# A change to a kernel

A Trainium2 kernel in raw Bass. Each change is traced through the code before it is run; then its result is given, and at the end why.

## The inputs

From the reference program:

~~~python
D_MODEL = 1024
BATCH = 1
SEQ = 256
DEPTH = 2
N_MIXERS = 2
N_MLA_LAYERS = (DEPTH + 1) // 2
N_DIL_LAYERS = DEPTH // 2
MLA_HEADS = 16
MLA_NOPE = 64
MLA_ROPE = 32
MLA_QK = MLA_NOPE + MLA_ROPE
MLA_V = 64
Q_LORA = 3 * D_MODEL // 8
KV_LORA = D_MODEL // 4
MLA_IN = Q_LORA + KV_LORA + MLA_ROPE
ROPE_THETA = 10000.0
Q_BLOCK = 128
DIL_GROUPS = ((128, 1), (512, 4), (2048, 16))
N_DIL_GROUPS = len(DIL_GROUPS)
DIL_HEADS = 16
DIL_HEAD_DIM = 64
DIL_IN = N_DIL_GROUPS * 3 * DIL_HEADS * DIL_HEAD_DIM
N_BUCKETS = 32
MAX_DISTANCE = 1024
D_FF = 4 * D_MODEL
N_MOD = 6
EPS = 1e-6
DEPTH_2 = 1
CHUNK = 64
MIX_WIDTH = D_MODEL
LRU_WIDTH = MIX_WIDTH // 2
LRU_BLOCKS = 8
LRU_BLOCK = LRU_WIDTH // LRU_BLOCKS
CONV_WIDTH = 4
LRU_C = 8.0
ATT_WIDTH = MIX_WIDTH - LRU_WIDTH
ATT_HEADS = 8
ATT_HEAD_DIM = ATT_WIDTH // ATT_HEADS
LEFT_CHUNKS = 8
BAND_CHUNKS = LEFT_CHUNKS + 1
REL_CLIP = 128
MEM_LEN = 256
MEM_HEADS = 4
MEM_HEAD_DIM = D_MODEL // MEM_HEADS
PEER_HEADS = 8
N_KEYS = 128
def setup_inputs(seed=0):
    out = dict(first_inputs(seed))
    for name, value in second_inputs(seed + 1).items():
        if name != "x":
            out[name + "_2"] = value
    return out
def setup_inputs(seed=0):
    import zlib
    import numpy as np
    out = dict(_drawn_inputs(seed))
    spreads = {}
    factors = {'norm_mix': 4.784,
     'mla_g_qa': 8.0,
     'mla_g_kva': 3.97,
     'mla_g_q': 8.0,
     'mla_g_k': 8.0,
     'dil_g_q': 8.0,
     'dil_g_k': 8.0,
     'rel_bias': 2.779,
     'conv_b_2': 2.688,
     'gate_a_b_2': 8.0,
     'gate_x_b_2': 8.0,
     'norm_grp_a_2': 3.547,
     'norm_grp_b_2': 3.643,
     'norm_cross_2': 8.0,
     'norm_mem_2': 8.0,
     'norm_ffn_2': 23.756,
     'norm_final_2': 7.937}
    for name, (base, spread) in spreads.items():
        noise = np.random.default_rng([zlib.crc32(name.encode()), seed]).standard_normal(out[name].shape)
        drawn = base * np.exp(spread * noise) if base else spread * noise
        out[name] = jnp.asarray(drawn.astype(out[name].dtype))
    for name, factor in factors.items():
        out[name] = (out[name] * factor).astype(out[name].dtype)
    return out
~~~

## The kernel

This version passes the check below. Parts that the changes do not touch are left out, as marked.

~~~python
from collections import deque
from contextlib import ExitStack
from itertools import chain
import numpy as np
import concourse.bass as bass
from concourse import mybir
ALU = mybir.AluOpType
ACT = mybir.ActivationFunctionType
F32 = mybir.dt.float32
I32 = mybir.dt.int32
U32 = mybir.dt.uint32
AX = mybir.AxisListType
# ... lines 13 to 44 left out
    def wait_ge(self, sem, value):
        if value > self.known.get(id(sem), 0):
            self.known[id(sem)] = value
            self.e.wait_ge(sem, value)
# ... lines 49 to 57 left out
PE_ADA = (0, 1, 3, 5)
# ... lines 59 to 88 left out
    beside = {3: ("conv", 0), 4: ("conv", 1), 5: ("conv", 2), 6: ("conv", 3), 8: ("gates", 0), 9: ("lam", 0),
              10: ("decay", 0), 12: ("scan", 0)}
# ... lines 91 to 145 left out
    quads, sums, gathered, last = 0, [], 0, -9
# ... lines 147 to 151 left out
        sums = []
# ... lines 153 to 224 left out
PLAN = []
def plan():
    out = []
    def add(name, n, cols=1024, first=0):
        out.extend((name, first + i, cols) for i in range(n))
    add("mla_w_in", 8, 672)
    for kind, i in MLA_ORDER:
# ... lines 232 to 239 left out
    for kind, i, j in DIL_ORDER:
        if kind in ("dil_v", "dil_qk", "dil_w_o"):
# ... lines 242 to 244 left out
    for kind, name, blk in MIX_ORDER + CROSS_ORDER:
# ... lines 246 to 251 left out
PLAN = plan()
UNIT_OF = {(name, blk): u for u, (name, blk, _) in enumerate(PLAN)}
AHEAD = NSPLIT - 1
def buffers(nc, ctx):
    b = Bufs()
    count = [0]
    def sb(name, cols, dt=F32, where=ctx):
        count[0] += 1
        return where.enter_context(nc.sbuf_tensor(f"{name}_{count[0]}", [128, cols], dt))[:]
    def pair(name, cols, where):
        return [sb(name + "h", cols, F32R, where), sb(name + "l", cols, F32R, where)]
    b.xT = sb("xT", 2048)
    b.xs3 = b.xT.rearrange("p (k t) -> p k t", k=8)
# ... lines 265 to 269 left out
    b.mod = sb("mod", 96)
    b.col = sb("col", 64)
    b.lt = b.col[:, 32:60].rearrange("p (z n) -> p z n", z=7)
    b.psum = ctx.enter_context(nc.psum_tensor("psum", [128, 8, 512], F32))
# ... lines 274 to 279 left out
    m.hh = pair("mla_h", 2048, s)
# ... lines 281 to 317 left out
    m.ring = m.na[:, 0:1024]
    s.close()
    b.mlp = []
    for layer in range(2):
        s = ExitStack()
        m = Bufs()
        m.hh = pair("mlp_h", 2048, s)
        m.sq = sb("mlp_sq", 2048, where=s)
        m.tmp = sb("mlp_tmp", 768, where=s)
        m.h1 = pair("h1", 8192, s)
        m.rbf = sb("rb", 1024, where=s)
# ... lines 329 to 334 left out
    m.hh = pair("dil_h", 2048, s)
    m.qk = sb("qk", 2 * 6 * 256, where=s).rearrange("p (b z t) -> p b z t", b=2, z=6)
    with ExitStack() as values:
        m.vtf = sb("vt", 8 * 768, where=values)
# ... lines 339 to 341 left out
    m.work = sb("work", 2048, where=s)
    m.st = sb("dst", 64, where=s).rearrange("p (t s h) -> p t s h", t=2, s=2)
# ... lines 344 to 348 left out
        m.key = sb("key", 64, where=early)
# ... lines 350 to 352 left out
    sq = [sb("head_squares", 512, where=s) for _ in range(3)]
    m.hsq, m.hrq = [sq[0], sq[2], sq[2]], [sq[1], sq[0], sq[1]]
    s.close()
# ... lines 356 to 369 stand in the diff
    m.B2f = sb("B2", 4096, where=s)
    m.B2 = m.B2f.rearrange("p (h t n) -> p h t n", h=8, t=2)
    m.xp = sb("xp", 1040, where=s).rearrange("p (c t) -> p c t", c=4)
    for name in ("ge", "q2", "k2", "xc", "ra", "ia", "La"):
# ... lines 374 to 386 left out
        else:
# ... lines 388 to 393 stand in the diff
    m.y = pair("y", 2048, s)
# ... lines 395 to 397 left out
    m.hh = pair("cross_h", 2048, s)
    m.sq = sb("cross_sq", 2048, where=s)
    m.tmp = sb("cross_tmp", 768, where=s)
    m.ring = sb("cross_ring", 1024, where=s)
    m.qM = sb("qM", 2048, where=s).rearrange("p (k t) -> p k t", k=8)
    m.work = sb("cross_work", 3072, where=s)
# ... lines 404 to 411 left out
    m.sq, m.skTf, m.tmp = tail[0][:, 0:2048], tail[1][:, 0:2048], tail[4][:, 0:768]
# ... lines 413 to 451 left out
def vc(b, name, i, n=1):
    a, m = VEC[name]
    return b.vec[:, a + i:a + i + n]
def sp(pair, k, n=256, a=0, w=None):
    return [x[:, k * n + a:k * n + a + (n - a if w is None else w)] for x in pair]
# ... lines 457 to 460 left out
def tensor_program(e, b, S, at):
# ... lines 462 to 464 left out
    ident, ones, blk = cc(b, "ident"), cc(b, "ones"), cc(b, "blk")
    def take(*name):
        i, sem, key = free.popleft()
        if sem is not None:
            pe.wait_ge(sem, at[key])
        at[("bank",) + name] = i
        return b.psum[:, i, :]
    def give(*name, sem, key):
        free.append((at[("bank",) + name], sem, key))
    def mm(o, l, r, start, stop, mark=None, loose=False):
        i = e.matmul(o, l, r, start=start, stop=stop, skip_group_check=loose)
        if mark:
            i.then_inc(S.pe, 1)
            n[0] += 1
            at[mark] = n[0]
    def mm3(o, l, r, start, stop, unit=False, loose=False):
        e.matmul(o, l[0], r[0], start=start, stop=False, skip_group_check=loose)
        e.matmul(o, l[0], r[1], start=False, stop=False, skip_group_check=loose)
        i = e.matmul(o, l[1], r[0], start=False, stop=stop, skip_group_check=loose)
        if unit:
            i.then_inc(S.unit, 1)
    def tr(o, i, mark=None):
# ... lines 487 to 491 left out
    def weights(name, blk_):
        u = UNIT_OF[name, blk_]
        pe.wait_ge(S.lo, u + 1)
        return u % NSPLIT
    def wsp(j, a, m):
        return [b.wh[j][:, a:a + m], b.wl[j][:, a:a + m]]
    def phase(name):
        at["phase", "pe", name] = n[0]
    def opening(tag, name, src, src_at, out_sem, first=0):
        ps = take(tag, 0)
# ... lines 502 to 508 left out
        give(tag, 0, sem=out_sem, key=(tag, "out", 0))
    def project(tag, name, m, src, src_at, out_sem, first=0, after=None):
        for c in range(m // 128):
            if not after and c < 2:
                if c == 0:
                    opening(tag, name, src, src_at, out_sem, first)
                continue
            if c % 2 == 0:
                ps = take(tag, c // 2)
            j = weights(name, first + c)
            for k in range(8):
                if c == 0:
                    sem, key = src_at(k)
                    pe.wait_ge(sem, at[key])
                z = (c % 2) * 256
                mm3(ps[:, z:z + 256], wsp(j, k * 128, 128), sp(src, k), k == 0, k == 7, unit=k == 7)
            if c % 2:
                give(tag, c // 2, sem=out_sem, key=(tag, "out", c // 2))
            if after:
                after(c)
    def tok_units(tag, name, first, src, src_at, width, out_sem):
        ps = take(tag)
# ... lines 531 to 539 left out
        give(tag, sem=out_sem, key=(tag, "out"))
    def to_feature(tag, src3, nk, width, out_sem, src_at):
        for c0 in range(0, nk, 2):
            m = min(2, nk - c0)
            ps = take(tag, c0)
            sem, key = src_at
# ... lines 546 to 552 left out
    def norm_sums(tag, nk, sq):
        q3 = sq.rearrange("p (k t) -> p k t", k=nk)
        ps = take(tag, "sum")
# ... lines 556 to 558 left out
        give(tag, "sum", sem=S.act, key=(tag, "ms"))
    def square_sums(tag, c2, ring):
        if c2 == 0:
            take(tag, "total")
        ps = b.psum[:, at["bank", tag, "total"], :]
        pe.wait_ge(S.act, at[tag, "square", c2])
        r = ring[:, (c2 % 2) * 512:(c2 % 2) * 512 + 512]
        for j in range(2):
            mm(ps[:, 0:256], ones, r[:, j * 256:j * 256 + 256], c2 == 0 and j == 0, c2 == 3 and j == 1,
# ... lines 568 to 581 stand in the diff
        if c % 2 == 0:
            take(tag, c // 2)
        ps = b.psum[:, at["bank", tag, c // 2], :]
        j = weights(name, c)
        for k in range(8):
            sem, key = src_at(k)
            pe.wait_ge(sem, at[key])
            z = (c % 2) * 256
            mm3(ps[:, z:z + 256], wsp(j, k * 128, 128), sp(src, k), k == 0, k == 7, unit=k == 7)
        if c % 2:
            give(tag, c // 2, sem=out_sem, key=(tag, "out", c // 2))
    def token_unit(tag, name, c, src, src_at, out_sem):
        c2, h = c // 2, c % 2
        if h == 0:
            take(tag, c2)
        ps = b.psum[:, at["bank", tag, c2], :]
        j = weights(name, c)
        for t in range(2):
            for k in range(4):
                sem, key = src_at(4 * h + k)
# ... lines 602 to 606 left out
    def rows_unit(tag, name, k, x, first, last):
# ... lines 608 to 611 left out
        for c in range(8):
            o = b.psum[:, at["bank", tag, c // 2], (c % 2) * 256:(c % 2) * 256 + 256]
            w, done = wsp(j, c * 128, 128), last and c % 2 == 1
# ... lines 615 to 665 left out
    def mla():
# ... lines 667 to 684 left out
        def turn_row(o, i, mark=None):
# ... lines 686 to 782 left out
            give("mod col", g, sem=S.dve, key=("mod", "out", g))
# ... lines 784 to 824 left out
        ps = take("n0", "sum")
# ... lines 826 to 847 left out
        for kind, i in MLA_ORDER:
# ... lines 849 to 858 left out
            elif kind == "modrow":
                give("mod", i, sem=S.act, key=("mod", "row", i))
# ... lines 861 to 874 left out
        for c2 in range(4):
            square_sums("mla_o", c2, m.ring)
    def mlp(layer, norm):
# ... lines 878 to 898 stand in the diff
        yield
# ... lines 900 to 923 left out
    def dilated():
# ... lines 925 to 987 left out
        def rows(i):
# ... lines 989 to 993 left out
            for c in range(8):
                o = b.psum[:, at["bank", "dil_o", c // 2], (c % 2) * 256:(c % 2) * 256 + 256]
                w, x = wsp(j, c * 128, 128), m.o[:, i]
                first, last = i == 0 and c % 2 == 0, i == 7 and c % 2 == 1
# ... lines 998 to 1004 left out
        for kind, i, z in DIL_ORDER:
# ... lines 1006 to 1027 left out
        for c2 in range(4):
            give("dil_o", c2, sem=S.dve, key=("dil_o", "out", c2))
            square_sums("dil_o", c2, m.work)
    def mixer2():
        m = b.mix
        phase("mix")
        def memory():
            yield
            yield
            yield
# ... lines 1038 to 1044 stand in the diff
                ps = take("gate", c)
                pe.wait_ge(S.dve, at["conv", c])
                pe.wait_ge(S.gates, 16)
                mm(ps[:, 0:256], m.gw[:, c, :], m.xc[:, c, :], True, True)
                mm(ps[:, 256:512], m.gw[:, 4 + c, :], m.xc[:, c, :], True, True, mark=("gates", c))
# ... lines 1050 to 1056 stand in the diff
            r0 = (h % 2) * 64
            for t in range(2):
                mm(ps[:, t * 256:t * 256 + 256], m.q2[r0:r0 + 64, h // 2, t * 128:t * 128 + 128],
                   m.k2[r0:r0 + 64, h // 2, :], True, True, mark=mark if t else None)
        work = m.work.rearrange("p (z b n) -> p z b n", z=2, b=3)
        step = attention_steps("chunk", 8, scores, lambda h, kb: m.v2[:, kb, h * 64:h * 64 + 64], 64, work[:, 1],
                               work[:, 0], S.act)
        side = memory()
        squares = {"ya": m.xcf, "yb": m.work[:, 0:1024]}
# ... lines 1066 to 1072 stand in the diff
                    feature_unit("mk", name, i, m.memT, mem_at, S.act)
                elif name == "w_mem_v":
                    token_unit("mv", name, i, m.memT, mem_at, S.act)
                else:
                    pe.wait_ge(S.dve, at["ya" if i < 4 else "yb", "lo", i % 4])
# ... lines 1078 to 1086 left out
    def cross():
# ... lines 1088 to 1090 left out
        src_at = lambda k: (S.pool if k % 2 else S.dve, ("n5", "lo", k))
        def scores(h, ps, mark):
            pe.wait_ge(S.act, at["mq", "out", h])
# ... lines 1094 to 1101 left out
        work = m.work.rearrange("p (z b n) -> p z b n", z=2, b=3)
        step = attention_steps("mem", 4, scores, values, 256, work[:, 1], work[:, 0], S.dve)
        for kind, name, i in CROSS_ORDER:
# ... lines 1105 to 1116 left out
        for c2 in range(4):
            square_sums("mo", c2, m.ring)
    def peer():
        m = b.peer
        phase("peer")
        src_at = lambda k: (S.pool if k % 2 else S.dve, ("n6", "lo", k))
        for kind, i, x in PEER_ORDER:
# ... lines 1124 to 1160 left out
        acc = [[take("acc", t, h) for h in range(2)] for t in range(2)]
# ... lines 1162 to 1180 left out
def scalar_program(e, b, S, at, d):
    ac = Engine(e)
    n = [0]
    nhi = [0]
    eps = cc(b, "eps")
    def act(o, i, f, mark=None, **kw):
        e.activation(o, i, f, **kw).then_inc(S.act, 1)
        n[0] += 1
        if mark:
            at[mark] = n[0]
        return n[0]
# ... lines 1192 to 1198 left out
    def unit(name, blk):
        u = UNIT_OF[name, blk]
        ahead(u)
        return u
    def bank(*name):
        return b.psum[:, at[("bank",) + name], :]
# ... lines 1205 to 1209 left out
    def rsqrt(tag, src, scale, x, y):
        act(x, src, ACT.Identity, scale=scale, bias=eps, mark=(tag, "ms"))
        ac.wait_ge(S.act, n[0])
        act(y, x, ACT.Abs_reciprocal_sqrt, mark=(tag, "rs0"))
# ... lines 1214 to 1220 left out
    def norm_high(tag, nk, dst, sq):
        for k in range(nk):
            z = slice(k * 256, k * 256 + 256)
            ac.wait_ge(S.dve, at[tag, "scaled", k])
            act(dst[0][:, z], sq[:, z], ACT.Copy, mark=(tag, "hi", k))
    def square(tag, c2, ring, after):
        ac.wait_ge(S.dve, at[after])
        if c2 >= 2:
            ac.wait_ge(S.pe, at[tag, "squares", c2 - 2])
        r = ring[:, (c2 % 2) * 512:(c2 % 2) * 512 + 512]
# ... lines 1231 to 1243 stand in the diff
            z = slice(k * 256, k * 256 + 256)
            ac.wait_ge(S.dve, at[tag, "scaled", k])
            if shift is None:
# ... lines 1247 to 1257 stand in the diff
    def attention_steps(tag, nh, scale, biased, sbuf, ptb, st, per, out):
        def step(i):
            if i < nh:
                src = sbuf[:, i % 3, :] if biased else bank(tag, "s", i)
# ... lines 1262 to 1273 left out
    def mla():
# ... lines 1275 to 1281 left out
        act(m.ccol, m.ccol, ACT.Silu, mark="c col")
# ... lines 1283 to 1285 left out
        act(b.cond, b.cond, ACT.Silu, mark=("cond",))
        ac.wait_ge(S.dve, at["angles"])
        act(m.trig, m.trig, ACT.Sin, mark=("trig",))
# ... lines 1289 to 1391 left out
        for kind, i in MLA_ORDER:
# ... lines 1393 to 1402 left out
            elif kind in ("qT", "kT"):
                ac.wait_ge(S.pe, at[kind, "turned", i])
                act((m.qT if kind == "qT" else m.kT)[0:96, i:i + 2, :],
                    bank(kind, i)[0:96].rearrange("p (c t) -> p c t", c=2), ACT.Copy,
                    scale=vc(b, "g_q" if kind == "qT" else "g_k", 0)[0:96, :], mark=(kind, "out", i))
            elif kind == "modrow":
                ac.wait_ge(S.pe, at["mod", 4 * i + 3])
                ac.wait_ge(S.pe, at["mod", "col", i - 2] if i >= 2 else at["ada", "col", PE_ADA[-1]])
# ... lines 1411 to 1420 left out
        for c2 in range(4):
            square("mla_o", c2, m.ring, ("mla_o", "out", c2))
    def mlp(layer, norm, sums):
        m, tag = b.mlp[layer], f"mlp{layer}"
        phase(tag)
        _, shift = shift_gain(b, layer, 3)
        norm_x(norm, sums, shift, m.hh, m.sq, m.tmp)
        for c in range(32):
            u = unit("mlp_w1", 32 * layer + c)
            if c % 2:
                c2 = c // 2
                r = m.rb[:, c2 % 2, :]
                ac.wait_ge(S.unit, u + 1)
                if c2 >= 2:
                    ac.wait_ge(S.dve, at[(tag, 1), "h1", c2 - 2])
# ... lines 1436 to 1450 stand in the diff
        def step(i):
# ... lines 1452 to 1486 left out
        for kind, i, z in DIL_ORDER:
# ... lines 1488 to 1525 left out
            elif kind == "root square":
                ac.wait_ge(S.act, at["root", i, z])
# ... lines 1528 to 1536 left out
        for c2 in range(4):
            square("dil_o", c2, m.work, ("dil_o", "out", c2))
# ... lines 1539 to 1545 stand in the diff
                ac.wait_ge(S.act, n[0])
                act(m.iaf, m.mt[:, t, :], ACT.Square, scale=1.0 / 32, accum_out=m.sm[:, t:t + 1])
# ... lines 1548 to 1553 left out
            for c in range(0, 8, 2):
                ac.wait_ge(S.pe, at[("memT", c), "turned", 0])
                for k in range(2):
                    act(m.memT[0][:, (c + k) * 256:(c + k) * 256 + 256],
                        bank(("memT", c), 0)[:, k * 256:k * 256 + 256], ACT.Copy, scale=vc(b, "memn", c + k),
                        mark=(("memT", c), "hi"))
                yield
# ... lines 1561 to 1572 stand in the diff
            ac.wait_ge(S.pe, at[mark])
            act(m.at[:, c2 * 512:c2 * 512 + 512], bank("chunk", "o", c2), ACT.Copy, mark=("chunk", "out", c2))
        work = m.work.rearrange("p (z b n) -> p z b n", z=2, b=3)
        step = attention_steps("chunk", 8, 1.0, True, work[:, 0], work[:, 1], m.st, 4, attended)
        side = memory()
        src = {"ya": m.Laf, "yb": m.at}
        sq = {"ya": m.xcf, "yb": m.work[:, 0:1024]}
# ... lines 1580 to 1591 stand in the diff
                        mark=("mk", "out", i // 2))
# ... lines 1593 to 1623 left out
        for c2 in range(4):
# ... lines 1625 to 1629 left out
    def cross():
        m, x = b.cross, b.mix
        phase("cross")
        work = m.work.rearrange("p (z b n) -> p z b n", z=2, b=3)
        step = attention_steps("mem", 4, 1.0 / 16, False, work[:, 0], work[:, 1], m.st, 1,
                               lambda c2, mark: split_out("mem", c2, x.memT, mark))
        for kind, name, i in CROSS_ORDER:
# ... lines 1637 to 1648 left out
        for c2 in range(4):
# ... lines 1650 to 1656 left out
        for kind, i, x in PEER_ORDER:
# ... lines 1658 to 1727 left out
def vector_program(e, b, S, at):
    ve = Engine(e)
    n = [0]
    nlo = [0]
    def op(i, mark=None):
# ... lines 1733 to 1737 left out
    def own():
        ve.wait_ge(S.dve, n[0])
    def tt(o, x, y, f, mark=None):
        return op(e.tensor_tensor(o, x, y, f), mark)
# ... lines 1742 to 1745 left out
    def stt(o, x, s, y, f0, f1, mark=None):
        return op(e.scalar_tensor_tensor(out=o, in0=x, scalar=s, in1=y, op0=f0, op1=f1), mark)
    def ttr(o, x, y, f0, f1, init, acc, mark=None):
        return op(e.tensor_tensor_reduce(out=o, in0=x, in1=y, scale=1.0, scalar=init, op0=f0, op1=f1, accum_out=acc),
                  mark)
    def cp(o, x, mark=None):
        return op(e.tensor_copy(o, x), mark)
    def red(o, x, f, mark=None):
        return op(e.tensor_reduce(o, x, AX.X, f), mark)
    def recip(o, x, mark=None):
# ... lines 1756 to 1763 left out
    def unit(name, blk):
        u = UNIT_OF[name, blk]
        ahead(u)
        return u
    def bank(*name):
        return b.psum[:, at[("bank",) + name], :]
# ... lines 1770 to 1793 left out
    def tick(every=1):
        ticks[0] += 1
        if ticks[0] % every == 0:
            next(mods, None)
    def mod_until(first):
        while groups[0] <= first:
            next(mods)
    def rsqrt(tag, x, y, o):
        ve.wait_ge(S.act, at[tag, "rs0"])
        tt(o, y, y, ALU.mult)
        own()
        if (tag, "mean") in at:
            ve.wait_ge(S.act, at[tag, "mean"])
# ... lines 1807 to 1812 stand in the diff
        own()
        s3, q3 = (x.rearrange("p (k t) -> p k t", k=nk) for x in (src, sq))
# ... lines 1815 to 1817 left out
    def norm_split(tag, nk, gain, shift, dst, sq):
        def low(k):
            z = slice(k * 256, k * 256 + 256)
            ve.wait_ge(S.act, at[tag, "hi", k])
# ... lines 1822 to 1832 left out
    def norm_x(tag, gain, shift, dst, sq, tmp, beside=None):
        def low(k):
            z = slice(k * 256, k * 256 + 256)
            if shift is None and k % 2:
                return
            ve.wait_ge(S.act, at[tag, "hi", k])
            if shift is None:
                tt(dst[1][:, z], sq[:, z], dst[0][:, z].bitcast(F32), ALU.subtract, mark=(tag, "lo", k))
            else:
                stt(dst[1][:, z], sq[:, z], shift(k), dst[0][:, z].bitcast(F32), ALU.add, ALU.subtract,
                    mark=(tag, "lo", k))
        rsqrt(tag, tmp[:, 256:512], tmp[:, 512:768], tmp[:, 0:256])
        if beside:
            ahead(beside)
        own()
        for k in range(8):
            z = slice(k * 256, k * 256 + 256)
            stt(sq[:, z], b.xT[:, z], gain(k), tmp[:, 0:256], ALU.mult, ALU.mult, mark=(tag, "scaled", k))
            if k:
                low(k - 1)
        low(7)
    def modulated(layer, part, gain):
        first = 48 * layer + 8 * (part + 1)
        o = b.col[:, 8 * (2 * layer + (part > 0)):8 * (2 * layer + (part > 0)) + 8]
        own()
# ... lines 1858 to 1876 stand in the diff
                ve.wait_ge(S.pe, at[tag, "done", c // 2])
            else:
                ve.wait_ge(S.unit, u + 1)
            xs, y = b.xT[:, c * 256:c * 256 + 256], bank(tag, c // 2)[:, (c % 2) * 256:(c % 2) * 256 + 256]
# ... lines 1881 to 1884 left out
    def split_out(tag, c2, dst):
        z = slice(c2 * 512, c2 * 512 + 512)
        ve.wait_ge(S.act, at[tag, "o hi", c2])
# ... lines 1888 to 1915 left out
    def mla():
# ... lines 1917 to 1966 left out
        rs = m.ntmp[:, 0:256]
# ... lines 1968 to 2071 left out
        for kind, i in MLA_ORDER:
# ... lines 2073 to 2090 left out
            elif kind == "modcol":
                ve.wait_ge(S.pe, at["mod", "col", i])
# ... lines 2093 to 2104 left out
    def mlp(layer, norm, every, last):
        m, tag = b.mlp[layer], f"mlp{layer}"
        phase(tag)
        gain, shift = modulated(layer, 3, vc(b, "norm_mlp", 8 * layer, 8))
        norm_x(norm, gain, shift, m.hh, m.sq, m.tmp)
        for c in range(32):
            unit("mlp_w1", 32 * layer + c)
            if c % 2:
                c2 = c // 2
                r, q, z = m.rb[:, c2 % 2, :], m.sb2[:, c2 % 2, :], slice(c2 * 512, c2 * 512 + 512)
                ve.wait_ge(S.act, at[(tag, 1), "out", c2])
                tt(q, r, r, ALU.mult)
                own()
# ... lines 2118 to 2143 stand in the diff
        ve.wait_ge(S.act, at["lam exp",])
        ts(lt[:, 2], lt[:, 1], 2.0, None, ALU.add)
# ... lines 2146 to 2168 left out
    def bias(t):
# ... lines 2170 to 2189 left out
        def compare(gq):
            pq = m.pF[:, 64 + t * 128:64 + t * 128 + 128].unsqueeze(1).broadcast_to([128, 4, 128])
# ... lines 2192 to 2205 left out
    def dilated():
# ... lines 2207 to 2210 left out
        gain, shift = modulated(1, 0, vc(b, "norm_mix", 8, 8))
# ... lines 2212 to 2266 left out
        for kind, i, z in DIL_ORDER:
# ... lines 2268 to 2284 left out
        for c in range(8):
            if c < 6:
                ve.wait_ge(S.pe, at["dil_o", "done", c // 2])
            else:
                ve.wait_ge(S.unit, u + 1)
            xs = b.xT[:, c * 256:c * 256 + 256]
            stt(xs, bank("dil_o", c // 2)[:, (c % 2) * 256:(c % 2) * 256 + 256], b.mod[:, 64 + c:65 + c], xs, ALU.mult,
                ALU.add, mark=("dil_o", "out", c // 2))
# ... lines 2293 to 2299 stand in the diff
            rsqrt("mem", m.sm[:, 4:6], m.sm[:, 6:8], m.sm[:, 2:4])
# ... lines 2301 to 2305 left out
            for c in range(0, 8, 2):
                ve.wait_ge(S.act, at[("memT", c), "hi"])
                for k in range(2):
                    z = slice((c + k) * 256, (c + k) * 256 + 256)
# ... lines 2310 to 2317 stand in the diff
                own()
                stt(m.xc[:, c, :], m.xp[:, c, j:j + 256], vc(b, "conv_w", 4 * j + c), m.xc[:, c, :], ALU.mult,
# ... lines 2320 to 2325 left out
        work = m.work.rearrange("p (z b n) -> p z b n", z=2, b=3)
        step = attention_steps("chunk", 8, 1.0, m.B2, work[:, 0], m.st, 4, None)
# ... lines 2328 to 2334 stand in the diff
                conv(i)
# ... lines 2336 to 2348 left out
            elif kind == "scan":
                ve.wait_ge(S.act, at["mult",])
                tt(m.iaf, m.iaf, m.xcf, ALU.mult)
                own()
# ... lines 2353 to 2359 stand in the diff
            elif kind == "tail":
                x = 0 if name == "ya" else 1
                src, sq = (m.Laf, m.xcf) if name == "ya" else (m.at, m.work[:, 0:1024])
                norm_scaled(name, src, 4, sq, m.sq[:, 768 * x:768 * x + 768])
            elif kind == "split":
                x, gain = (0, "grp_a") if name == "ya" else (1, "grp_b")
# ... lines 2366 to 2368 left out
    def cross():
        m, x = b.cross, b.mix
        phase("cross")
        work = m.work.rearrange("p (z b n) -> p z b n", z=2, b=3)
        step = attention_steps("mem", 4, 1.0 / 16, None, work[:, 0], m.st, 1, lambda c2: split_out("mem", c2, x.memT))
        for kind, name, i in CROSS_ORDER:
# ... lines 2375 to 2422 left out
    def peer():
# ... lines 2424 to 2427 left out
        for kind, i, x in PEER_ORDER:
# ... lines 2429 to 2474 left out
        def coef_low(i):
            ve.wait_ge(S.act, at["coef hi", i])
# ... lines 2477 to 2484 left out
        ve.wait_ge(S.act, at["final square",])
# ... lines 2486 to 2494 left out
                    mark=("final", t))
# ... lines 2496 to 2502 stand in the diff
def pool_program(e, b, S, at, d):
    po = Engine(e)
    n = [0]
    def tt(o, x, y, f, mark):
        e.tensor_tensor(o, x, y, f).then_inc(S.pool, 1)
        n[0] += 1
        at[mark] = n[0]
    def phase(name):
        at["phase", "pool", name] = n[0]
        po.wait_ge(S.pe, at["phase", "pe", name])
        po.wait_ge(S.act, at["phase", "act", name])
        po.wait_ge(S.dve, at["phase", "dve", name])
    def modulation():
        i = 0
        for first, count in MOD_GROUPS:
            for c in range(count + 2):
                if c < count:
                    if i >= 2:
                        po.wait_ge(S.dve, at["ada", i - 2])
# ... lines 2522 to 2529 left out
    def tick(count, every=1):
        for _ in range(count):
            ticks[0] += 1
            if ticks[0] % every == 0:
                next(mods, None)
    def mod_until(first):
        while groups[0] <= first:
            next(mods)
    def lows(tag, m):
        for k in range(1, 8, 2):
            z = slice(k * 256, k * 256 + 256)
            po.wait_ge(S.act, at[tag, "hi", k])
            tt(m.hh[1][:, z], m.sq[:, z], m.hh[0][:, z].bitcast(F32), ALU.subtract, (tag, "lo", k))
    def mla():
# ... lines 2544 to 2546 left out
        po.wait_ge(S.early[15], 16)
        piece(0)
        piece(1)
        for kind, i in MLA_ORDER:
            if kind == "mod":
                po.wait_ge(S.pe, at["mod", i])
# ... lines 2553 to 2556 left out
    def dilated():
# ... lines 2558 to 2562 left out
        tick(sum(kind == "tick" for kind, i, z in DIL_ORDER))
        mod_until(80)
# ... lines 2565 to 2574 stand in the diff
        e.dma_start(m.skTf, d["skT"]).then_inc(S.skT, 16)
        lows("n6", m)
        iota = cc(b, "iota")
        for q in range(64):
            o1, o2 = m.one[2 * (q // 32) + q % 2]
            po.wait_ge(S.dve, at["selT", q // 32])
            if q % 32 >= 2:
                po.wait_ge(S.pe, at["one", "mm", q - 2])
# ... lines 2583 to 2588 left out
        po.wait_ge(S.unit, UNIT_OF["ev", 0])
        e.dma_start(m.nf, d["norm_final"]).then_inc(S.norm_final, 16)
    mla()
    phase("mlp0")
# ... lines 2593 to 2599 stand in the diff
    phase("cross")
    lows("n5", b.cross)
    peer()
def sync_program(e, b, S, at, d, out):
    sy = Engine(e)
    def weights(u):
        name, blk, cols = PLAN[u]
        if u >= NRAW:
            sy.wait_ge(S.lo, u - NRAW + 1)
        e.dma_start(b.raw[u % NRAW][:, 0:cols], d[name][blk][:, 0:cols]).then_inc(S.raw[u % NRAW], 16)
    def early(i):
        j, h = divmod(i, 2)
        src = d["ada_k"][2 * PE_ADA.index(j) + h] if j in PE_ADA else d["ada_w"][j if h else 8 + j]
        e.dma_start(b.mla.first[:, i * 1024:(i + 1) * 1024], src).then_inc(S.early[i], 16)
    e.dma_start(b.xT, d["xT"]).then_inc(S.c_x, 16)
# ... lines 2615 to 2632 left out
def semaphores(nc, ctx):
    S = Sems()
    def sem(name):
        return ctx.enter_context(nc.semaphore("s_" + name))
    S.pe, S.act, S.dve, S.pool = sem("pe"), sem("act"), sem("dve"), sem("pool")
    S.hi, S.lo, S.unit = sem("hi"), sem("lo"), sem("unit")
    S.raw = [sem(f"raw{i}") for i in range(NRAW)]
    S.early = [sem(f"early{i}") for i in range(16)]
    S.ak = [sem(f"ada_piece{i}") for i in range(2)]
    S.c_col = sem("c_col")
    S.ada = [sem(f"ada{i}") for i in range(2)]
    S.c_con, S.c_vec, S.c_x, S.c_cond, S.c_mem = sem("con"), sem("vec"), sem("x"), sem("cond"), sem("mem")
    S.pos_col, S.pos_rows, S.tables, S.mask = sem("pos_col"), sem("pos_rows"), sem("tables"), sem("mask")
    S.rb, S.gates, S.skT, S.norm_final, S.out = (sem("rb"), sem("gates"), sem("skT"), sem("norm_final"), sem("out"))
# ... lines 2647 to 2649 left out
    b, S, at = buffers(nc, ctx), semaphores(nc, ctx), Marks()
# ... lines 2651 to 2655 left out
    at.counting = False
# ... lines 2657 to 2673 left out
TOK = np.array([r + 4 * s + 16 * l for r in range(4) for s in range(4) for l in range(16)])
def constants():
    con = np.zeros((128, NCON), np.float32)
    def put(name, a):
        at, n = CON[name]
# ... lines 2679 to 2685 left out
    seq, lows = bucket_order()
# ... lines 2687 to 2689 left out
    put("lo", np.tile(low, 4)[:, None])
# ... lines 2691 to 2701 left out
def bucket_order():
    first = list(range(8)) + [15, 27, 50, 91, 166, 305, 559]
    first = list(range(9)) + [15, 27, 50, 91, 166, 305, 559]
    seq, lows = [], []
# ... lines 2706 to 2712 left out
def stationary(w, cols=128):
    k, n = w.shape
    return np.ascontiguousarray(w.reshape(k // 128, 128, n // cols, cols).transpose(2, 1, 0, 3)).reshape(
        n // cols, 128, -1)
# ... lines 2717 to 2719 left out
def lay_out(i):
# ... lines 2721 to 2726 left out
    a["ada_k"] = np.ascontiguousarray(w.reshape(2, 4, 128, -1, 256).transpose(3, 0, 2, 1, 4)).reshape(-1, 128, 1024)
# ... lines 2728 to 2734 stand in the diff
    a["mla_w_o"] = np.ascontiguousarray(i["mla_w_o"][0]).reshape(8, 128, 1024)
# ... lines 2736 to 2755 left out
        at, n = VEC[name]
        vec[:c.shape[0], at:at + n] = c
    for name, src in [("norm_mix", "norm_mix"), ("norm_mlp", "norm_mlp"), ("ada_b", "ada_b"),
                      ("g_qa", "mla_g_qa"), ("g_kva", "mla_g_kva"), ("norm_mix_2", "norm_mix_2"),
                      ("conv_w", "conv_w_2"), ("conv_b", "conv_b_2"), ("gate_a_b", "gate_a_b_2"),
                      ("gate_x_b", "gate_x_b_2"), ("lam", "lru_lambda_2"), ("grp_a", "norm_grp_a_2"),
                      ("grp_b", "norm_grp_b_2"), ("cross", "norm_cross_2"), ("memn", "norm_mem_2"),
                      ("ffn", "norm_ffn_2")]:
# ... lines 2764 to 2770 left out
    xp = i["x"][0][TOK]
# ... lines 2772 to 2817 left out
~~~

## The check

Each version is built for the chip and then run in the instruction-level simulator with its race detector on. The run must end, and the outputs must be finite and agree with the reference within bounds. A version can fail by a data race, a semaphore race, a deadlock, NaN or inf, wrong values, a read of memory that it has not written, or a refusal by the build. The simulator fills memory that was never written with NaN and refuses most reads of bytes that still belong to an earlier tile.

## Change 1, to the kernel above

~~~diff
--- before.py
+++ after.py
@@ -356,14 +356,15 @@
     lent.close()
     keep = ExitStack()
     m = b.mix = Bufs()
+    m.memx = sb("memx", 2048, where=keep)
+    m.ring = sb("mix_ring", 1024, where=keep)
+    m.hh = pair("mix_h", 2048, keep)
     m.memT = pair("memT", 2048, keep)
-    m.memx = sb("memx", 2048, where=keep)
     m.mt = m.memx.rearrange("p (t n) -> p t n", t=2)
     m.kM = m.memx.rearrange("p (k t) -> p k t", k=8)
     m.vM = sb("vM", 2048, where=keep).rearrange("p (t n) -> p t n", t=2)
     s = ExitStack()
     m.sq = sb("mix_sq", 2048, where=s)
-    m.hh = pair("mix_h", 2048, s)
     m.tmp = sb("mix_tmp", 768, where=s)
     m.gwf = sb("gw", 1024, where=s)
     m.gw = m.gwf.rearrange("p (z n) -> p z n", z=8)
@@ -388,6 +389,7 @@
             m.Laf, m.La = flat, flat.rearrange("p (c t) -> p c t", c=4)
     m.v2 = sb("v2", 1024, where=s).rearrange("p (t n) -> p t n", t=2)
     m.sm = sb("sm", 8, where=s)
+    m.rc = sb("rc", 2, where=s)
     m.at = sb("at", 1024, where=s)
     m.work = sb("mix_work", 3072, where=s)
     m.st = sb("mst", 64, where=s).rearrange("p (s h t) -> p s h t", s=4, h=8)
@@ -568,14 +570,24 @@
                mark=(tag, "squares", c2) if j else None)
         if c2 == 3:
             give(tag, "total", sem=S.act, key=(tag, "ms"))
-    def residual(tag, name, src, src_at, ring):
-        def after(c):
-            if c >= 2 and c % 2 == 0:
-                square_sums(tag, c // 2 - 1, ring)
-        project(tag, name, 1024, src, src_at, S.dve, after=after)
-        square_sums(tag, 3, ring)
+    def tile_sum(tag, k, ring):
+        if k == 0:
+            take(tag, "total")
+        ps = b.psum[:, at["bank", tag, "total"], :]
+        pe.wait_ge(S.act, at[tag, "square", k])
+        mm(ps[:, 0:256], ones, ring[:, (k % 4) * 256:(k % 4) * 256 + 256], k == 0, k == 7, mark=(tag, "squares", k),
+           loose=True)
+        if k == 7:
+            give(tag, "total", sem=S.act, key=(tag, "ms"))
+    def root_columns(tag, rs):
+        ps = take(tag, "roots")
+        pe.wait_ge(S.dve, at[tag, "root"])
+        for t in range(2):
+            mm(ps[:, t:t + 1], rs[:, t * 128:t * 128 + 128], ident[:, 0:1], True, True,
+               mark=(tag, "roots") if t else None)
+        give(tag, "roots", sem=S.dve, key=(tag, "root columns"))
     def feature_unit(tag, name, c, src, src_at, out_sem):
-        if c < 2 and tag in ("in2", "mq", "pq"):
+        if c < 2 and tag in ("mq", "pq"):
             if c == 0:
                 opening(tag, name, src, src_at, out_sem)
             return
@@ -878,21 +890,22 @@
         m, tag = b.mlp[layer], f"mlp{layer}"
         phase(tag)
         project((tag, 1), "mlp_w1", 4096, m.hh, lambda k: (S.dve, (norm, "lo", k)), S.act, first=32 * layer)
-        acc = [take(tag, 2, i) for i in range(4)]
-        for s in range(32):
-            j = weights("mlp_w2", 32 * layer + s)
-            pe.wait_ge(S.dve, at[(tag, 1), "h1", s // 2])
-            for c in range(8):
-                o, w, h = acc[c // 2][:, (c % 2) * 256:(c % 2) * 256 + 256], wsp(j, c * 128, 128), sp(m.h1, s)
-                if s == 31 and c in (1, 3, 5):
-                    mm(o, w[0], h[0], False, False, loose=True)
-                    mm(o, w[0], h[1], False, False, loose=True)
-                    mm(o, w[1], h[0], False, True, loose=True, mark=((tag, 2), "done", c // 2))
-                else:
-                    mm3(o, w, h, s == 0 and c % 2 == 0, s == 31 and c == 7, unit=c == 7, loose=True)
-        for c2 in range(4):
-            give(tag, 2, c2, sem=S.dve, key=((tag, 2), "out", c2))
-            square_sums((tag, 2), c2, m.rbf)
+        for c in range(8):
+            if c % 2 == 0:
+                take(tag, 2, c // 2)
+            o = b.psum[:, at["bank", tag, 2, c // 2], (c % 2) * 256:(c % 2) * 256 + 256]
+            for q in range(4):
+                j = weights("mlp_w2", 32 * layer + 4 * c + q)
+                for k in range(8):
+                    pe.wait_ge(S.dve, at[(tag, 1), "h1", 4 * q + k // 2])
+                    mm3(o, wsp(j, k * 128, 128), sp(m.h1, 8 * q + k), q == 0 and k == 0, q == 3 and k == 7,
+                        unit=k == 7, loose=True)
+                if c and q == 1:
+                    tile_sum((tag, 2), c - 1, m.rbf)
+            if c % 2:
+                give(tag, 2, c // 2, sem=S.dve, key=((tag, 2), "out", c))
+        if layer == 0:
+            tile_sum((tag, 2), 7, m.rbf)
     def bias(t):
         m = b.dil
         tabs = m.tabs.rearrange("p v x (k e h) -> p v x k e h", k=4, e=3)
@@ -1038,7 +1051,7 @@
             for c in range(0, 8, 2):
                 to_feature(("memT", c), m.mt[:, :, c * 128:], 2, 128, S.dve, (S.dve, ("mem", "scaled")))
                 yield
-        src_at = lambda k: (S.pool if k % 2 else S.dve, ("n4", "lo", k))
+        src_at = lambda k: (S.dve, ("n4", "lo", k))
         mem_at = lambda k: (S.dve, (("memT", k & ~1), "out", 0))
         def gates():
             for c in range(4):
@@ -1050,7 +1063,7 @@
                 give("gate", c, sem=S.act, key=("sigmoids", c))
         def scores(h, ps, mark):
             if h == 0:
-                pe.wait_ge(S.act, at["in2", "out", 7])
+                pe.wait_ge(S.pool, at["in2", "scaled", 7])
                 pe.wait_ge(S.dve, at["B2"])
             if h == 2:
                 pe.wait_ge(S.act, at["v2", "out", 1])
@@ -1066,7 +1079,11 @@
         for kind, name, i in MIX_ORDER:
             if kind == "unit":
                 if name == "w_in_2":
-                    feature_unit("in2", name, i, m.hh, src_at, S.act)
+                    feature_unit("in2", name, i, m.hh, src_at, S.dve if i < 8 else S.act)
+                    if i == 0:
+                        tile_sum(("mlp1", 2), 7, b.mlp[1].rbf)
+                    if i == 4:
+                        root_columns("n4", m.tmp[:, 0:256])
                 elif name == "w_in_2v":
                     token_unit("v2", name, i, m.hh, src_at, S.act)
                 elif name == "w_mem_k":
@@ -1231,13 +1248,25 @@
         act(r, b.xT[:, c2 * 512:c2 * 512 + 512], ACT.Square, mark=(tag, "square", c2))
         if c2 == 2:
             act(b.col[:, 60:61], eps, ACT.Abs_reciprocal_sqrt)
-    def norm_x(tag, sums, shift, dst, sq, tmp, beside=None):
-        ac.wait_ge(S.pe, at[sums, "squares", 3])
+    def tile_square(tag, k, ring):
+        ac.wait_ge(S.dve, at[tag, "out", k])
+        if k >= 4:
+            ac.wait_ge(S.pe, at[tag, "squares", k - 4])
+        act(ring[:, (k % 4) * 256:(k % 4) * 256 + 256], b.xs3[:, k, :], ACT.Square, mark=(tag, "square", k))
+        if k == 6:
+            act(b.col[:, 60:61], eps, ACT.Abs_reciprocal_sqrt)
+    def tile_high(tag, sums, k, gain, dst):
+        ac.wait_ge(S.dve, at[sums, "out", k])
+        act(dst[0][:, k * 256:k * 256 + 256], b.xs3[:, k, :], ACT.Copy, scale=gain, mark=(tag, "hi", k))
+    def root_x(tag, sums, tmp, last=3):
+        ac.wait_ge(S.pe, at[sums, "squares", last])
         act(tmp[:, 512:768], bank(sums, "total")[:, 0:256], ACT.Abs_reciprocal_sqrt, scale=1.0 / 1024, bias=eps,
             mark=(tag, "rs0"))
         act(tmp[:, 256:512], bank(sums, "total")[:, 0:256], ACT.Identity, scale=1.0 / 1024, bias=eps,
             mark=(sums, "ms"))
         at[tag, "mean"] = n[0]
+    def norm_x(tag, sums, shift, dst, sq, tmp, beside=None, last=3):
+        root_x(tag, sums, tmp, last)
         if beside:
             ahead(beside)
         for k in range(8):
@@ -1247,11 +1276,6 @@
                 act(dst[0][:, z], sq[:, z], ACT.Copy, mark=(tag, "hi", k))
             else:
                 act(dst[0][:, z], sq[:, z], ACT.Identity, bias=shift(k), mark=(tag, "hi", k))
-    def residual(tag, name, ring):
-        for c in range(8):
-            unit(name, c)
-            if c % 2:
-                square(tag, c // 2, ring, (tag, "out", c // 2))
     def split_out(tag, c2, dst, mark):
         ac.wait_ge(S.pe, at[mark])
         act(dst[0][:, c2 * 512:c2 * 512 + 512], bank(tag, "o", c2), ACT.Copy, mark=(tag, "o hi", c2))
@@ -1436,15 +1460,20 @@
                 act(r, bank((tag, 1), c2), ACT.Relu, mark=((tag, 1), "out", c2))
                 ac.wait_ge(S.act, n[0])
                 act(m.h1[0][:, c2 * 512:c2 * 512 + 512], r, ACT.Square, mark=((tag, 1), "hi", c2))
+        def after(k):
+            if layer:
+                tile_high("n4", (tag, 2), k, vc(b, "norm_mix_2", k), m.hh)
+            tile_square((tag, 2), k, m.rbf)
         for s in range(32):
             unit("mlp_w2", 32 * layer + s)
-        for c2 in range(4):
-            square((tag, 2), c2, m.rbf, ((tag, 2), "out", c2))
+            if s and s % 4 == 0:
+                after(s // 4 - 1)
+        after(7)
     def dilated():
         m = b.dil
         phase("dil")
         _, shift = shift_gain(b, 1, 0)
-        norm_x("n2", ("mlp0", 2), shift, m.hh, m.work[:, 0:2048], m.vtf[:, 0:768])
+        norm_x("n2", ("mlp0", 2), shift, m.hh, m.work[:, 0:2048], m.vtf[:, 0:768], last=7)
         ac.wait_ge(S.dve, at["tab diff"])
         act(m.tabs[:, 0, 0, :], m.ot[:, 0:192], ACT.Copy, mark=("tabs", "hi"))
         wk = [m.work[:, i * 512:(i + 1) * 512] for i in range(4)]
@@ -1539,7 +1568,6 @@
     def mixer2():
         m = b.mix
         phase("mix")
-        norm_x("n4", ("mlp1", 2), None, m.hh, m.sq, m.tmp)
         def memory():
             ac.wait_ge(S.c_mem, 16)
             for t in range(2):
@@ -1561,12 +1589,13 @@
         def out(c2, u):
             kind, c = "xgqk"[c2 // 2], 2 * (c2 % 2)
             tag, p3 = ("in2", "out", c2), bank("in2", c2).rearrange("p (c t) -> p c t", c=2)
-            ac.wait_ge(S.unit, u + 1)
             if kind == "x":
-                act(m.xp[:, c:c + 2, 3:259], p3, ACT.Copy, mark=tag)
-            elif kind == "g":
-                act(m.ge[:, c:c + 2, :], p3, ACT.Gelu_apprx_tanh, mark=tag)
+                return
+            if kind == "g":
+                ac.wait_ge(S.dve, at[tag])
+                act(m.ge[:, c:c + 2, :], m.ge[:, c:c + 2, :], ACT.Gelu_apprx_tanh, mark=("gelu", c // 2))
             else:
+                ac.wait_ge(S.unit, u + 1)
                 dst = m.q2 if kind == "q" else m.k2
                 act(dst[:, c:c + 2, :], p3, ACT.Copy, scale=0.125 if kind == "q" else 1.0, mark=tag)
         def attended(c2, mark):
@@ -1580,12 +1609,16 @@
         for kind, name, i in MIX_ORDER:
             if kind == "unit":
                 u = unit(name, i)
+                if (name, i) == ("w_in_2", 0):
+                    root_x("n4", ("mlp1", 2), m.tmp, 7)
                 if i % 2 and name == "w_in_2":
                     out(i // 2, u)
                 elif i % 2 and name == "w_in_2v":
                     ac.wait_ge(S.unit, u + 1)
-                    act(m.v2[:, :, i // 2 * 256:i // 2 * 256 + 256],
-                        bank("v2", i // 2).rearrange("p (t n) -> p t n", t=2), ACT.Copy, mark=("v2", "out", i // 2))
+                    ac.wait_ge(S.dve, at["n4", "root columns"])
+                    for t in range(2):
+                        act(m.v2[:, t, i // 2 * 256:i // 2 * 256 + 256], bank("v2", i // 2)[:, t * 256:t * 256 + 256],
+                            ACT.Copy, scale=m.rc[:, t:t + 1], mark=("v2", "out", i // 2))
                 elif i % 2 and name == "w_mem_k":
                     ac.wait_ge(S.unit, u + 1)
                     act(m.kM[:, i - 1:i + 1, :], bank("mk", i // 2).rearrange("p (c t) -> p c t", c=2), ACT.Copy,
@@ -1807,6 +1840,10 @@
         stt(o, x, -0.5, o, ALU.mult, ALU.mult)
         own()
         stt(o, o, 1.5, y, ALU.add, ALU.mult)
+    def tile_low(tag, k, gain, dst):
+        z = slice(k * 256, k * 256 + 256)
+        ve.wait_ge(S.act, at[tag, "hi", k])
+        stt(dst[1][:, z], b.xT[:, z], gain, dst[0][:, z].bitcast(F32), ALU.mult, ALU.subtract, mark=(tag, "lo", k))
     def norm_scaled(tag, src, nk, sq, tmp):
         rs = tmp[:, 0:256]
         rsqrt(tag, tmp[:, 256:512], tmp[:, 512:768], rs)
@@ -1858,19 +1895,6 @@
         stt(o, b.mod[:, first:first + 8], 1.0, gain, ALU.add, ALU.mult)
         own()
         return shift_gain(b, layer, part)
-    def residual(tag, name, gate):
-        for c in range(8):
-            u = unit(name, c)
-            if c % 2:
-                ve.wait_ge(S.unit, u + 1)
-                ps = bank(tag, c // 2)
-                for j in range(2):
-                    k = c - 1 + j
-                    xs, y = b.xT[:, k * 256:k * 256 + 256], ps[:, j * 256:j * 256 + 256]
-                    if gate is None:
-                        tt(xs, y, xs, ALU.add, mark=(tag, "out", c // 2))
-                    else:
-                        stt(xs, y, gate(k), xs, ALU.mult, ALU.add, mark=(tag, "out", c // 2))
     def rows_residual(tag, u, gate):
         for c in range(8):
             if c < 6:
@@ -2118,26 +2142,33 @@
                 ve.wait_ge(S.act, at[(tag, 1), "hi", c2])
                 tt(m.h1[1][:, z], q, m.h1[0][:, z].bitcast(F32), ALU.subtract, mark=((tag, 1), "h1", c2))
             tick(every)
-        for s in range(32):
-            u = unit("mlp_w2", 32 * layer + s)
-            tick(every)
-        mod_until(last)
-        own()
-        for c in range(8):
-            if c < 6:
-                ve.wait_ge(S.pe, at[(tag, 2), "done", c // 2])
-            else:
-                ve.wait_ge(S.unit, u + 1)
+        def after(c):
+            ve.wait_ge(S.unit, UNIT_OF["mlp_w2", 32 * layer + 4 * c + 3] + 1)
             src = bank(tag, 2, c // 2)[:, (c % 2) * 256:(c % 2) * 256 + 256]
-            g, xs, mark = b.mod[:, 48 * layer + 40 + c:48 * layer + 41 + c], b.xs3[:, c, :], ((tag, 2), "out", c // 2)
+            g, xs, mark = b.mod[:, 48 * layer + 40 + c:48 * layer + 41 + c], b.xs3[:, c, :], ((tag, 2), "out", c)
             if layer:
                 t = m.sq[:, c * 256:c * 256 + 256]
                 stt(t, src, g, xs, ALU.mult, ALU.add)
                 own()
                 cp(xs.rearrange("p (l s r) -> p l s r", l=16, s=4), t.rearrange("p (r s l) -> p l s r", r=4, s=4),
                    mark=mark)
+                own()
             else:
                 stt(xs, src, g, xs, ALU.mult, ALU.add, mark=mark)
+        mod_until(48 * layer + 40)
+        own()
+        for s in range(32):
+            c = s // 4 - 1
+            if c >= 0 and s % 4 == 0:
+                after(c)
+            unit("mlp_w2", 32 * layer + s)
+            if layer and c >= 0 and s % 4 == 0:
+                tile_low("n4", c, vc(b, "norm_mix_2", c), m.hh)
+            tick(every)
+        after(7)
+        if layer:
+            tile_low("n4", 7, vc(b, "norm_mix_2", 7), m.hh)
+        mod_until(last)
     def softplus():
         lt, lam = b.lt, vc(b, "lam", 0, 4)
         ts(lt[:, 0], lam, -1.0, 0.0, ALU.mult, ALU.max)
@@ -2293,7 +2324,6 @@
     def mixer2():
         m = b.mix
         phase("mix")
-        norm_x("n4", lambda k: vc(b, "norm_mix_2", k), None, m.hh, m.sq, m.tmp)
         op(e.memset(m.xp[:, :, 0:3], 0.0))
         def memory():
             yield
@@ -2310,8 +2340,14 @@
                     stt(m.memT[1][:, z], bank(("memT", c), 0)[:, k * 256:k * 256 + 256], vc(b, "memn", c + k),
                         m.memT[0][:, z].bitcast(F32), ALU.mult, ALU.subtract, mark=(("memT", c), "out", 0))
                 yield
+        rs = m.tmp[:, 0:256]
+        def scaled(c2, u):
+            c = 2 * (c2 % 2)
+            ve.wait_ge(S.unit, u + 1)
+            tt(m.ge[:, c:c + 2, :] if c2 > 1 else m.xp[:, c:c + 2, 3:259],
+               bank("in2", c2).rearrange("p (c t) -> p c t", c=2), rs.unsqueeze(1).broadcast_to([128, 2, 256]), ALU.mult,
+               mark=("in2", "out", c2))
         def conv(c):
-            ve.wait_ge(S.act, at["in2", "out", 1])
             own()
             ts(m.xc[:, c, :], m.xp[:, c, 0:256], vc(b, "conv_w", c), vc(b, "conv_b", c), ALU.mult, ALU.add)
             for j in range(1, 4):
@@ -2328,7 +2364,16 @@
         side = memory()
         for kind, name, i in MIX_ORDER:
             if kind == "unit":
+                if name == "w_in_2" and i % 2 and i < 8:
+                    scaled(i // 2, UNIT_OF[name, i])
                 u = unit(name, i)
+                if (name, i) == ("w_in_2", 0):
+                    rsqrt("n4", m.tmp[:, 256:512], m.tmp[:, 512:768], rs)
+                    at["n4", "root"] = n[0]
+                    own()
+                if (name, i) == ("w_in_2", 5):
+                    ve.wait_ge(S.pe, at["n4", "roots"])
+                    cp(m.rc, bank("n4", "roots")[:, 0:2], mark=("n4", "root columns"))
             elif kind == "memory":
                 next(side, None)
             elif kind == "conv":
@@ -2353,7 +2398,7 @@
                 for c in range(4):
                     op(e.tensor_tensor_scan(m.La[:, c, :], m.ra[:, c, :], m.ia[:, c, :], 0.0, ALU.mult, ALU.add))
                 own()
-                ve.wait_ge(S.act, at["in2", "out", 3])
+                ve.wait_ge(S.act, at["gelu", 1])
                 tt(m.Laf, m.Laf, m.gef, ALU.mult, mark="lru")
             elif kind == "step":
                 step(i)
@@ -2496,7 +2541,7 @@
     mla()
     mlp(0, "n1", 2, 48)
     dilated()
-    mlp(1, "n3", 4, 88)
+    mlp(1, "n3", 3, 88)
     mixer2()
     cross()
     peer()
@@ -2565,10 +2610,16 @@
     def mixer2():
         m = b.mix
         phase("mix")
+        po.wait_ge(S.unit, UNIT_OF["mlp_w2", 63] + 1)
         e.dma_start(m.mt, d["mem"]).then_inc(S.c_mem, 16)
-        lows("n4", m)
         e.dma_start(m.gwf, d["gates"]).then_inc(S.gates, 16)
         e.dma_start(m.B2f, d["rb"]).then_inc(S.rb, 16)
+        po.wait_ge(S.dve, at["n4", "root"])
+        for c2 in range(4, 8):
+            po.wait_ge(S.act, at["in2", "out", c2])
+            for c in range(2 * (c2 % 2), 2 * (c2 % 2) + 2):
+                z = (m.q2 if c2 < 6 else m.k2)[:, c, :]
+                tt(z, z, m.tmp[:, 0:256], ALU.mult, ("in2", "scaled", c2))
     def peer():
         m = b.peer
         phase("peer")
@@ -2593,7 +2644,7 @@
     tick(64, 2)
     dilated()
     phase("mlp1")
-    tick(64, 4)
+    tick(64, 3)
     for _ in mods:
         pass
     mixer2()
@@ -2728,7 +2779,8 @@
     a["c_col"] = np.ascontiguousarray(i["c"][0].reshape(8, 128).T)
     a["c_row"] = np.ascontiguousarray(i["c"])
     a["mlp_w1"] = np.concatenate([stationary(w) for w in i["mlp_w1"]])
-    a["mlp_w2"] = np.ascontiguousarray(i["mlp_w2"]).reshape(64, 128, 1024)
+    a["mlp_w2"] = np.concatenate([np.ascontiguousarray(stationary(w).reshape(8, 128, 4, 1024).transpose(0, 2, 1, 3))
+                                  .reshape(32, 128, 1024) for w in i["mlp_w2"]])
     a["mla_w_in"] = np.ascontiguousarray(i["mla_w_in"][0]).reshape(8, 128, 672)
     a["mla_w_qb"] = stationary(i["mla_w_qb"][0], 256)
     a["mla_w_kvb"] = stationary(i["mla_w_kvb"][0], 512)
~~~

### Trace

1. The hunks, in order.
- Buffers: the `keep` order becomes `memx`, new `mix_ring`, `mix_h`, `memT`; `mix_h` leaves `s`; `rc` (2 columns) is added.
- PE: `residual` goes; `tile_sum` and `root_columns` are new; "in2" leaves the `opening` path.
- PE `mlp`: w2 accumulates one output tile c at a time, half a bank each, over four units; `give` waits on `"out", c`; tile 7 of layer 1 is summed in `mixer2`.
- PE `mixer2`: lows come from DVE only; `scores` waits on Pool; banks in2 0 to 3 are released by DVE.
- ACT: new `tile_square`, `tile_high`, `root_x`; `after(k)` inside the w2 loop writes `m.hh` and `m.rbf`; n4 `norm_x` removed; Gelu in place; v2 scaled by `m.rc`.
- DVE: new `tile_low`; `after(c)` inside the w2 loop; `mod_until` moved up; `scaled`, `rsqrt("n4")`, copy to `m.rc`.
- Pool: waits on `S.unit`, scales `q2`/`k2`; `lows("n4")` removed; tick rates 4 to 3.
- Host: new `mlp_w2` layout.

2. Does the weight layout match? `stationary(w)` for w of [4096, 1024] gives [8, 128, 4096], indexed (c, p, kk*128+col). The reshape and transpose give unit 4c+q holding kk = 8q..8q+7. `wsp(j, k*128, 128)` meets `sp(m.h1, 8*q+k)`, and the wait key `4*q + k//2` equals (8q+k)//2, with maximum 15. Indices agree.

3. Are the accumulation flags right? Each c starts at `q == 0 and k == 0` and stops at `q == 3 and k == 7`. For odd c the start clears the bits of the whole bank, but the even half is complete by then. The Trainium skill, "PSUM — Partial Sum Buffer", states that such a start clears bits and leaves data. `tile_sum` uses its own bank, started at k == 0. The values survive.

4. Do two engines meet in one bank? Take layer 0 and U = `UNIT_OF["mlp_w2", 0]`.
- PE takes a bank at c = 0 and writes columns 0:256 with units U..U+3; `S.unit` reaches U+4 at the last matmul.
- At c = 1, `take` is skipped and PE writes columns 256:512 of the same bank with units U+4..U+7.
- DVE at s = 4 runs `after(0)`: `ve.wait_ge(S.unit, UNIT_OF[..., 3] + 1)`, value U+4, then `stt(xs, src, g, xs, ...)` reads columns 0:256 of `bank(tag, 2, 0)`.
The old code read a bank only after its `"done"` mark or the last unit, when both halves were finished. The read now follows the even half alone.

5. What holds PE's unit U+4 back from that read? Its waits are `pe.wait_ge(S.dve, at[(tag, 1), "h1", ...])`, long met, and `weights`: `pe.wait_ge(S.lo, u + 1)`. DVE issues `after(c)` before `unit("mlp_w2", s)`, but `unit` calls `ahead(u)` and `AHEAD = NSPLIT - 1`. The body of `ahead` is left out; by its name and constant the split of U+4 is issued at s = 4 − AHEAD, before `after(0)` for any NSPLIT of 2 or more. So `S.lo` ≥ U+5 carries no knowledge of the read. The first PE wait that follows the read is in `tile_sum((tag, 2), 0)` at `c and q == 1`: ACT's `"square", 0`, which waits on DVE `"out", 0`. That stands after units U+4 and U+5, 48 matmuls into the same bank on all 128 partitions. The PSUM page cited in step 3 states that a TensorE write and a VectorE read of one bank and quadrant collide even at disjoint columns. The bytes differ, the bank does not, and no semaphore orders the pair: a bank conflict at c = 0, 2, 4, 6 in both layers. Whether the detector tracks banks or bytes is not printed; the check names a bank conflict among its races.

6. Bank release. `give(tag, 2, c//2, ..., key "out", c)` at odd c waits for DVE's read of the odd half; the even half was read earlier in DVE's in-order queue, and in layer 1 `own()` separates the `stt` from the marked `cp`. The next taker is safe.

7. The square ring. Slot k%4 of `m.rbf`: ACT waits `"squares", k - 4` before rewriting for k = 4..7, and PE waits `"square", k` before reading. The first writes, k = 0..3, replace the Relu tiles if `m.rb` views `rbf`; DVE's reads of `r` precede `"out", 0` in its queue. ACT's `after(0)` at s = 4 follows `unit(4)`, whose ahead split needs unit 4+AHEAD−NSPLIT = 3 finished, which PE does without the square. PE's wait after unit 5 can be met, and no cycle forms.

8. `m.hh` of layer 1 rewritten with n4 highs and lows. ACT's `tile_high` waits on DVE `"out", k`, which follows `S.unit` ≥ U+4, so all w1 matmuls that read `m.hh` are complete. The reader in `mixer2` uses `b.mix.hh`, a different name (`mix_h`). Offsets in columns: mlp has hh at 0:4096, sq 4096:6144, tmp to 6912, h1 from 6912. The new mix order puts `memx` at 0, the ring at 2048, `mix_h` at 3072:7168 if both stacks start at one base. That does not coincide with `mlp_h` at 0:4096. Lines 329 to 334, where `b.mlp` is finished and bases or aliases may be set, are left out, so this stays open. On the printed lines `mix_h` has lost both its writers (`norm_x("n4")`, `lows("n4")`), and PE's first in2 matmul would read bytes not written under that name. This lies after `mlp0`, later than step 5.

9. Late `tile_sum` in `mixer2`. PE reads `b.mlp[1].rbf` slot 3 after in2 unit 0. Pool's DMAs wait `S.unit` ≥ last w2 unit + 1, which precedes that read; an overlap of `gw`, `B2` or `memx` with `rbf` depends on the base, which is left out.

10. The n4 root chain. ACT `root_x` waits `"squares", 7`; DVE `rsqrt` waits `"rs0"` and `"mean"`; `own()` follows, so `scaled` reads a finished `rs`. `root_columns` multiplies `rs[:, 128t:128t+128]` by `ident[:, 0:1]` and yields row 0 as a column, correct since the sums are replicated by `ones`. DVE copies after `"roots"`, and ACT waits `"root columns"` before using `m.rc`. Closed by those waits.

11. Scaling of the projections. `scaled` waits `S.unit` ≥ u+1 at odd i, after both halves of its bank, and has one PSUM input. ACT's Gelu waits DVE `at[tag]`; the scan waits `"gelu", 1`. Pool touches only SBUF, waits `"root"` and ACT `"out", c2`; PE waits `"scaled", 7`, the count 8 of eight increments on disjoint tiles. `conv` drops its ACT wait and keeps `own()`, enough as DVE now writes `xp`.

12. Space grows by 1026 columns, 4104 bytes per partition; the total cannot be formed. `mod_until(48*layer + 40)` brings the gate columns before the first `after`, followed by `own()`.

13. Ranking. The unordered PE write and DVE read of one bank (step 5) comes first, in `mlp0` at c = 0 to 1, and lacks an ordering on every schedule. The `mix_h` question (step 8) comes later and rests on unseen lines. The forecast is a data race through a PSUM bank conflict.

Verdict before the run: it fails with a data race (chance of passing: 25 in 100).

### Result

The version failed with a data race.

~~~text
PsumBankConflict: PSUM bank conflict (core 0): DVE READ(psum) and the earlier PE WRITE(psum) both use PSUM bank 5, partitions 0-31, and nothing orders them: the earlier instruction is PE instruction #1703 and engine DVE is only synchronized with PE instructions through #1684.
Prior Instruction I-11750 :  PE Matmult out=[dt.float32@psum_set+2816:[[4096, 128], [1, 256]]] in=[dt.float32r@h1h_66_set+1536:[[8192, 128], [1, 256]], dt.float32r@wh_10_set+768:[[1024, 128], [1, 128]]] start_tensor_calc=False stop_tensor_calc=False tile_size=(128, 128) tile_position=(0, 0) 
Current Instruction I-5510 : DVE TensorScalarPtr wait:S[s_unit]>=62 out=[dt.float32@xT_1_set:[[2048, 128], [1, 256]]] in=[dt.float32@psum_set+2560:[[4096, 128], [1, 256]], dt.float32@mod_14_set+40:[[96, 128], [1, 1]], dt.float32@xT_1_set:[[2048, 128], [1, 256]]] op0=AluOpType.mult reverse0=False op1=AluOpType.add reverse1=False apply_transpose=False is_tensor_scalar_addr=False is_scalar_tensor_tensor=True is_tensor_tensor_scan=False negate_second_output=False  update:S[s_dve]++1
~~~

## Trying a fix

Step 5 found it: DVE's read at 2560 with `mod_14_set+40` is c = 0, released by `s_unit` 62; PE #1703 writes 2816, c = 1, past #1684, in bank 5. Here adjacent tiles get different banks: one per c keeps tilewise reads, unlike waiting for the pair.

~~~diff
--- before.py
+++ after.py
@@ -892,7 +892,6 @@
         project((tag, 1), "mlp_w1", 4096, m.hh, lambda k: (S.dve, (norm, "lo", k)), S.act, first=32 * layer)
         for c in range(8):
-            if c % 2 == 0:
-                take(tag, 2, c // 2)
-            o = b.psum[:, at["bank", tag, 2, c // 2], (c % 2) * 256:(c % 2) * 256 + 256]
+            take(tag, 2, c)
+            o = b.psum[:, at["bank", tag, 2, c], 0:256]
             for q in range(4):
                 j = weights("mlp_w2", 32 * layer + 4 * c + q)
@@ -903,6 +902,5 @@
                 if c and q == 1:
                     tile_sum((tag, 2), c - 1, m.rbf)
-            if c % 2:
-                give(tag, 2, c // 2, sem=S.dve, key=((tag, 2), "out", c))
+            give(tag, 2, c, sem=S.dve, key=((tag, 2), "out", c))
         if layer == 0:
             tile_sum((tag, 2), 7, m.rbf)
@@ -2145,5 +2143,5 @@
         def after(c):
             ve.wait_ge(S.unit, UNIT_OF["mlp_w2", 32 * layer + 4 * c + 3] + 1)
-            src = bank(tag, 2, c // 2)[:, (c % 2) * 256:(c % 2) * 256 + 256]
+            src = bank(tag, 2, c)[:, 0:256]
             g, xs, mark = b.mod[:, 48 * layer + 40 + c:48 * layer + 41 + c], b.xs3[:, c, :], ((tag, 2), "out", c)
             if layer:
~~~

Each tile now has a bank that PE leaves before DVE reads it, and `take` waits for that read before reuse. Eight tiles and the total need nine takes; if all eight banks circulate, c = 7 reuses the bank of c = 0 after `"out", 0`, so no cycle forms. The address match of `mlp_h` and `mix_h` from step 8 rests on left-out sizes and is the main remaining risk, though the new buffer order looks chosen for it. Chance of passing: 77 in 100.

The patched version read memory that it had not written, or went out of bounds.

~~~text
RuntimeError: Attempt to read data for sbuf tensor mix_hh_99 (id: 104) accessed memory that's potentially conflicting with
  - mlp_hh_70 (line 260, 
~~~

### A second try, on top of the first

The first fault is gone: the run passed both layers' tilewise reads, and the fault that step 8 left open now shows. The message, cut after `(line 260, `, refuses a read of `mix_hh_99` whose bytes still belong to `mlp_hh_70`. `h1h_66` stands four allocations after layer 0's high tile, which makes that tile 62, and eight tensors a layer are likely, so 70 is layer 1's. In `mlp`, `m` is `b.mlp[layer]`, so `tile_high("n4", ...)` and both `tile_low("n4", ...)` calls fill `mlp_h`; in `mixer2`, `feature_unit` and `token_unit` read `b.mix.hh`, which lost its writers with `norm_x("n4")` and `lows("n4")`. The repair must write the tensor that is read. Redirecting the three writers does this wherever the tiles lie; redirecting the readers would risk mix buffers overwriting `mlp_h`.

~~~diff
--- before.py
+++ after.py
@@ -1461,5 +1461,5 @@
         def after(k):
             if layer:
-                tile_high("n4", (tag, 2), k, vc(b, "norm_mix_2", k), m.hh)
+                tile_high("n4", (tag, 2), k, vc(b, "norm_mix_2", k), b.mix.hh)
             tile_square((tag, 2), k, m.rbf)
         for s in range(32):
@@ -2162,9 +2162,9 @@
             unit("mlp_w2", 32 * layer + s)
             if layer and c >= 0 and s % 4 == 0:
-                tile_low("n4", c, vc(b, "norm_mix_2", c), m.hh)
+                tile_low("n4", c, vc(b, "norm_mix_2", c), b.mix.hh)
             tick(every)
         after(7)
         if layer:
-            tile_low("n4", 7, vc(b, "norm_mix_2", 7), m.hh)
+            tile_low("n4", 7, vc(b, "norm_mix_2", 7), b.mix.hh)
         mod_until(last)
     def softplus():
~~~

Highs and lows are now written and read under one name, and the `"hi"` and `"lo"` waits stay. The new risk is that `mix_h` is written while layer 1 of the MLP still runs: over `mlp_h` this is safe, since every w1 matmul precedes the first `"out"`, but an overlap with live `h1` would not be. The conflict with `mlp_hh_70` suggests the bases coincide. Later hazards in `mixer2`, around the late tile sum, remain untested. Chance of passing: 77 in 100.

The patched version passed the check.

The pass confirms that both faults are cured, bank and tensor name; no hunk ran alone, nor any on a chip. Tilewise reads stay; c = 7 likely waits on `"out", 0`. "the run passed both layers' tilewise reads" says more than the message showed: in2's first read waits on lo 0, so layer 1's last reads were shown only by the pass. "wherever the tiles lie" is false: live `h1` would forbid it, and its place under `mix_h` rests on left-out lines; the pass shows only that the check met no conflict there. "suggests the bases coincide" is false too: with one base `mix_h` at 3072:7168 would miss `mlp_hh_70` at 0:2048.

## Why change 1 failed

The Trainium skill, "PSUM — Partial Sum Buffer", gives the rule: two engines on one bank × quadrant collide even at disjoint columns. The old `"done"` mark or last unit covered the whole bank. A chip would be harmed too: where the accesses overlap in time it raises `PSUM_COLLISION`, and the reader mostly gets wrong data (not run). Second rule: the bytes that a reader takes must be the ones that its producer wrote. In this check, another name is sure to serve only as a view of the same tensor, since the simulator refuses most reads of bytes that still belong to an earlier tile. The removed `norm_x("n4")` and `lows("n4")` wrote `mix_h` itself.

The trace in hindsight. The forecast was right. Step 5 decided it, by the true cause; its 48 matmuls recount as 2×8×3, but that window needs `NSPLIT` of 3 or more, which is not printed: at 2 the `S.lo` wait of unit U+5 would already follow the read in DVE's order, 24 matmuls in. It rested on the left-out `ahead` and on whether the detector tracks banks, and the first message settles both for unit U+4. Step 5's "the check names a bank conflict among its races" is false: the printed check names none. In the failing version, conflicts past c = 0 of layer 0 were not run.

Step 8's open question was a second fault: once the bank conflict was cured, the next run stopped on it. The refusal names the earlier tile's high half, which 3072:7168 would miss, so the two stacks do not start at one base as that step supposed. The patched version writes `b.mix.hh`.

Step 12's "Space grows by 1026 columns" holds for the mix phase. `mix_h` moved into `keep`, whose `memT` cross still reads, so cross likely grows by 1024+4096 = 5120 columns. The build accepted it. Steps 7 and 9 also leaned on left-out lines.

To carry over. When an accumulation is re-ordered so that outputs finish one at a time and are evacuated early, check whether the next output's matmuls write the same PSUM bank. Either the reader's wait must cover every write to that bank × quadrant, not only to its columns, or the later writes must wait for the read, or they must go to another bank or quadrant. When a producer moves into an earlier phase, check that it still writes the tensor that the consumer names.
